# Bidirectional chunked mLSTM layer followed by MLP and gated embedding stage

A Trainium2 kernel in Tile, and a series of changes to it. Each change is traced through the code, then its result is given.

The kernel projects 2048 tokens to keys, queries, values and output gates, the keys, queries and output gates of block 1 (chunks 8 to 15) by seven-product pair jobs in run7, those of block 0 by slab jobs in run, and the values of both blocks by v_jobs, and parks the results in DRAM tiles. Backward steps write a carry for each chunk but the last to cb_d, and a chunk loop then combines scores, forward state and backward carry, normalises, gates and multiplies by w_out; the MLP and the gated embedding stage follow. TensorE multiplies F32R high and low halves into PSUM, ScalarE and VectorE evacuate and do most of the splitting, and SP and GpSimd queues issue most of the DMAs. SBUF tiles rotate through tags H, O and S with fixed slot counts, and the strict engines V, A and TE keep the order of the code from `strict(V, A, TE)` until `strict()` ends that, before `run([v0, vj])`. Waits between engines follow from the recorded accesses to each tile.

## The inputs

The reference program's inputs, by name, type and shape:

~~~text
x: float32 [1, 2048, 1024]
p: float32 [1, 1, 2048, 256]
norm_mix: float32 [1, 1024]
norm_mlp: float32 [1, 1024]
norm_ple: float32 [1, 1024]
norm_final: float32 [1024]
mlstm_w_in: float32 [1, 1024, 3088]
mlstm_b_gates: float32 [1, 4, 4]
mlstm_head_norm: float32 [1, 1024]
mlstm_w_out: float32 [1, 1024, 1024]
pool_w_in: float32 [0, 1024, 1024]
pool_w_grp: float32 [0, 4, 256, 256]
pool_scale: float32 [0, 1024]
pool_w_out: float32 [0, 1024, 1024]
mlp_w1: float32 [1, 1024, 4096]
mlp_w2: float32 [1, 4096, 1024]
ple_w: float32 [1, 256, 1024]
ple_gate_w: float32 [1, 1024, 1024]
ple_gate_b: float32 [1, 1024]
~~~

## The kernel

This version passes the check below. Parts that the changes do not touch are left out, as marked.

~~~python
from contextlib import ExitStack
import concourse.bass as bass
import concourse.tile as tile
from concourse import mybir
from concourse.masks import make_identity
from concourse._compat import with_exitstack
F32 = mybir.dt.float32
F32R = mybir.dt.float32r
AF = mybir.ActivationFunctionType
ALU = mybir.AluOpType
AX = mybir.AxisListType
PSUM = bass.MemoryType.PSUM
DRAM = bass.MemoryType.DRAM
P = 128
S = 2048
D = 1024
KD = D // P
NC = S // P
H = 4
DK = 128
DV = 256
DVE = DV + 1
DVX = DV + 2
DFF = 4096
PLE = 256
EPS = 1e-6
NH = 43
NO = 7
QC, KC, VC, OC, GC = 0, 512, 1024, 2048, 3072
@with_exitstack
def hybrid_mlstm_kernel(
    ctx: ExitStack,
    tc: tile.TileContext,
    x: bass.AP,
    p: bass.AP,
    norm_mix: bass.AP,
    norm_mlp: bass.AP,
    norm_ple: bass.AP,
    norm_final: bass.AP,
# ... lines 40 to 49 left out
):
# ... lines 51 to 53 left out
    const = ctx.enter_context(tc.tile_pool(name="const", bufs=1))
    dram = ctx.enter_context(tc.tile_pool(name="dram", bufs=1, space=DRAM))
    psm = ctx.enter_context(tc.tile_pool(name="psm", bufs=1, space=PSUM))
    sb = ctx.enter_context(tc.tile_pool(name="sb", bufs=1))
    def ps_mm(name):
        return psm.tile([P, 512], F32, tag="mm", bufs=4, name=name)
    def ps_tr(name):
        return psm.tile([P, 512], F32, tag="tr", bufs=3, name=name)
    def ps_s(name):
        return psm.tile([P, 512], F32, tag="s", bufs=1, name=name)
    def Ht(name, shape, dt=F32):
        return sb.tile(shape, dt, tag="H", bufs=NH, name=name)
    def Ot(name, shape, dt=F32):
        return sb.tile(shape, dt, tag="O", bufs=NO, name=name)
    def St(name, shape, dt=F32):
        return sb.tile(shape, dt, tag="S", bufs=6, name=name)
    class Engine:
        def __init__(self, engine):
            self.engine, self.last, self.strict = engine, None, False
        def __getattr__(self, name):
            f = getattr(self.engine, name)
# ... lines 75 to 86 left out
    V, A, G, TE, SP = Engine(nc.vector), Engine(nc.scalar), nc.gpsimd, Engine(nc.tensor), nc.sync
# ... lines 88 to 95 left out
    def act(o_, i_, func, **kw):
        name = "sigmoid" if func == AF.Sigmoid else "exp_ln"
        if name == "exp_ln" and table["set"] != name:
            in_order(lambda: A.preload_act_table_set("natural_log_exp_and_others"))
        table["set"] = name
        in_order(lambda: A.activation(o_, i_, func, **kw))
    in_order(lambda: A.preload_act_table_set("natural_log_exp_and_others"))
    table["set"] = "exp_ln"
    ident = const.tile([P, P], F32, name="ident")
    make_identity(nc, ident)
    ones = const.tile([P, P], F32, name="ones")
    G.memset(ones, 1.0)
    gains = {nm: const.tile([P, KD], F32, name=f"g_{nm}") for nm in ("mix", "hn", "ple")}
    def gain_load(nm, g):
        SP.dma_start(gains[nm], g.rearrange("(k p) -> p k", p=P))
    kq_d = dram.tile([NC, P, 2, H, P], F32, name="kq_d")
    kt_d = dram.tile([NC * P, 4, P], F32, name="kt_d")
    g_d = dram.tile([NC, 16, P], F32, name="g_d")
    v_d = dram.tile([NC, P, D], F32, name="v_d")
    og_d = dram.tile([NC, P, KD, P], F32, name="og_d")
    cb_d = dram.tile([NC, P, 2, H, DVX], F32, name="cb_d")
    h1_d = dram.tile([NC, P, D], F32, name="h1_d")
    nm_d = dram.tile([NC, 2, H, P], F32, name="nm_d")
    in_d = dram.tile([NC, 2, H, P], F32, name="in_d")
    dc_d = dram.tile([P], F32, name="dc_d")
    def weave(main, side):
        n, done = len(main), 0
        for i, f in enumerate(main):
            upto = -(-(i + 1) * len(side) // n)
            for g in side[done:upto]:
                g()
            done = upto
            f()
    def split(hi, lo, src, eng=None):
        A.copy(hi, src)
        (eng or V).tensor_tensor(lo, src, hi.bitcast(F32), op=ALU.subtract)
    def rstd(ss, n, out=None):
        T = lambda nm: sb.tile([P, 8], F32, tag=nm, bufs=3, name=nm)[:, :n]
# ... lines 134 to 143 left out
    def small(nm, bufs=3):
        return sb.tile([P, 8], F32, tag=nm, bufs=bufs, name=nm)
# ... lines 146 to 149 left out
    class Weight:
        def __init__(self, src, shape):
            self.srcs = src if isinstance(src, list) else [src]
            self.shape = shape
        def dma(self, tile_=None):
            self.st = (tile_ or Ht)("wst", self.shape)
            at = 0
            for src in self.srcs:
                n = src.shape[-1]
                SP.dma_start(self.st[..., at:at + n], src)
                at += n
        def prep(self, eng=None, gain=None):
            self.hi = Ht("whi", self.shape, F32R)
            self.lo = Ht("wlo", self.shape, F32R)
            if gain is None:
                split(self.hi, self.lo, self.st, eng)
            else:
                A.activation(self.hi, self.st, AF.Copy, scale=gain)
                V.scalar_tensor_tensor(self.lo, self.st, gain, self.hi.bitcast(F32), op0=ALU.mult, op1=ALU.subtract)
            self.st = None
    def cols_w(w, c0, n=P):
        return Weight(w[:, c0:c0 + n].rearrange("(k p) n -> p k n", p=P), [P, KD, n])
    def rows_w(w, r0):
        return Weight(w[r0:r0 + P, :], [P, D])
    class Job:
        def __init__(self, groups, weights=(), side=()):
            self.groups, self.weights, self.side = groups, list(weights), list(side)
            self.ready = False
            self.at = [[] for _ in self.groups]
    def run(jobs):
        def dma(i):
            if i < len(jobs):
                for w in jobs[i].weights:
                    w.dma()
        for i, j in enumerate(jobs):
            if i == 0 and j.ready:
                dma(1)
            elif i == 0:
                dma(0)
                for w in j.weights:
                    w.prep()
                dma(1)
            dma(i + 2)
            nxt = [w.prep for w in jobs[i + 1].weights] if i + 1 < len(jobs) else []
            if any(j.at):
                for i, g in enumerate(j.groups):
                    for f in j.at[i] + (nxt if i == 0 else []) + [g]:
                        f()
            else:
                weave(j.groups, nxt + j.side)
    class Prep:
        order = staticmethod(lambda z: z.rearrange("p (j t) -> p j t", j=4))
        rows = staticmethod(lambda d, t: d[t])
        def __init__(self, load, gain, raws=None):
            self.load, self.gain = load, gain
            self.raw = raws
            self.hi, self.lo, self.pair = [None] * KD, [None] * KD, []
        def dma(self):
            if self.raw is None:
                self.raw = []
                for j in range(4):
                    t = Ot("raw", [P, D])
                    SP.dma_start(t, self.load(j))
                    self.raw.append(t)
# ... lines 214 to 223 left out
        def scale(self):
            r = rstd(self.ss[:, :4], 4)
            for j in range(4):
                V.tensor_scalar_mul(self.xs[j], self.raw[j], r[:, j:j + 1])
        def tr(self, k):
            pt = ps_tr("pt")
            for j in range(4):
# ... lines 231 to 236 left out
        def dma1(self, j):
            self.raw = self.raw or []
            t = Ot("raw", [P, D])
            SP.dma_start(t, self.load(j))
            self.raw.append(t)
# ... lines 242 to 274 left out
    def shuffle(dst, m, srcs, tile_=Ht):
# ... lines 276 to 278 left out
        for q in range(4):
            G.dma_start(dst[8 * m:8 * m + 8, :, q].rearrange("b i e -> i b e"),
                        y[32 * q:32 * q + 32].rearrange("i b j t -> i b (j t)"))
    def shuffled(src, m, tile_=Ht):
        z = tile_("z", [P, 2, 512])
        SP.dma_start(z, src[8 * m:8 * m + 8].rearrange("(k b) i q e -> (b i) k (q e)", b=4))
        return z
    def by_tile(z):
        return z.rearrange("p (q j t) -> p j q t", q=4, j=4)
# ... lines 288 to 290 left out
    class Early(Prep):
        order = staticmethod(by_tile)
        rows = staticmethod(lambda d, t: by_quad(d, t))
        def __init__(self, load, gain, name):
            super().__init__(load, gain)
            self.d = dram.tile([32, 32, 4, P], F32, name=name)
            self.z = [None] * 4
# ... lines 298 to 309 left out
        def get(self, m):
            self.z[m] = shuffled(self.d, m, Ot)
        def tr(self, k):
            t = Ht("xT", [P, 2, 512], F32R)
            g = self.gain[:, k:k + 1]
# ... lines 315 to 324 left out
    gcol = const.tile([P, P], F32, name="gcol")
    wcol = const.tile([P, P], F32, name="wcol")
    ecol = const.tile([P, P], F32, name="ecol")
    dcb = const.tile([P, P], F32, name="dcb")
    NF = DFF // P
    NQ = S // 256
    SEVEN = [("A11", "B11", 0), ("A12", "B21", 2), ("S2", "T2", 0), ("S1", "T1", 1), ("S3", "T3", 0),
             ("S4", "B22", 1), ("A22", "T4", 0)]
    sub_, add_ = ALU.subtract, ALU.add
    def products(A_, B_, n, after):
        ps = [None] * 3
        def product(i, an, bn, bk):
            def f():
                first = ps[bk] is None
                if first:
                    ps[bk] = (ps_mm, ps_mm, ps_tr)[bk]("p" + "abc"[bk])
                for k in range(n):
                    ah, al = A_.get(an, k)
                    bh, bl = B_.get(bn, k)
                    mm3(ps[bk], ah, al, bh, bl, first and k == 0, k == n - 1, skip_group_check=not first)
                after(i, ps[bk])
            return f
        return [product(i, *s) for i, s in enumerate(SEVEN)]
    def hi_lo(shape):
        n = 1
# ... lines 350 to 355 left out
    class Left:
        single = False
        def __init__(self, n):
            self.n, self.ops = n, {}
        def preps(self, eng, eng2=None):
            n, eng2 = self.n, eng2 or eng
            def alloc():
                if n > 2:
                    self.s = [Ht("sa", [P, 2, n, P]) for _ in range(2)]
                else:
                    t = Ht("sa", [P, 4, n, P])
                    self.s = [t[:, 0:2], t[:, 2:4]]
            def s12():
                alloc()
                (r1, r2), s = self.r, self.s[0]
                eng.tensor_tensor(s[:, 0], r1[:, :, P:], r2[:, :, P:], op=add_)
                eng.tensor_tensor(s[:, 1], s[:, 0], r1[:, :, :P], op=sub_)
            def s34():
                (r1, r2), s = self.r, self.s
                eng2.tensor_tensor(s[1][:, 0], r1[:, :, :P], r1[:, :, P:], op=sub_)
                eng2.tensor_tensor(s[1][:, 1], r2[:, :, :P], s[0][:, 1], op=sub_)
            def op(names, src, cut):
                def f():
                    t = src()
                    hl = hi_lo(t.shape)
                    split(hl[0], hl[1], t)
                    for i, nm in enumerate(names):
                        self.ops[nm] = lambda k, i=i: tuple(cut(x, i, k) for x in hl)
                return f
            by_col = lambda x, i, k: x[:, k, i * P:(i + 1) * P]
            by_row = lambda x, i, k: x[:, i, k]
            one = lambda x, i, k: x[:, k]
            if n > 2 and self.single:
                sums = {"S1": lambda: self.s[0][:, 0], "S2": lambda: self.s[0][:, 1],
                        "S3": lambda: self.s[1][:, 0], "S4": lambda: self.s[1][:, 1]}
                sop = {nm: op([nm], f, one) for nm, f in sums.items()}
                return [[s12, op(["A11"], lambda: self.r[0][:, :, :P], one)],
                        [op(["A12", "A22"], lambda: self.r[1], by_col)],
                        [s34, sop["S2"]], [sop["S1"]], [sop["S3"]], [sop["S4"]]]
            return [s12, op(["A11"], lambda: self.r[0][:, :, :P], by_col),
                    op(["A12", "A22"], lambda: self.r[1], by_col), s34,
                    op(["S1", "S2"], lambda: self.s[0], by_row),
                    op(["S3", "S4"], lambda: self.s[1], by_row)]
        def get(self, nm, k):
            return self.ops[nm](k)
    class LeftW(Left):
        single = True
        def __init__(self, w, c0):
            super().__init__(4)
            self.w, self.c0 = w, c0
        def dma(self):
            self.r = []
            for j in range(2):
                t = Ot("wst", [P, 4, 256])
                SP.dma_start(t, self.w[j * 512:j * 512 + 512, self.c0:self.c0 + 256].rearrange("(k p) n -> p k n", p=P))
                self.r.append(t)
    class Right1:
        def __init__(self):
            self.z, self.ops = {}, {}
        def split(self, nm):
            for m in range(2):
                hl = hi_lo([P, 2, 512])
                split(hl[0], hl[1], self.z[nm, m])
                self.ops[nm, m] = hl
        def get(self, nm, k):
            hi, lo = self.ops[nm, k // 2]
            return hi[:, k % 2], lo[:, k % 2]
    class Job7:
        def __init__(self, left, B_, n, after, prep=None):
            self.left, self.groups = left, products(left, B_, n, after)
            self.prep = left.preps(V) if prep is None else prep
            self.side, self.post = [], [[] for _ in self.groups]
    LEAD = 3
    def run7(jobs, deep=None):
        def dma(i):
            if i < len(jobs):
                jobs[i].left.dma()
        def both(fs):
            def f():
                for h in fs:
                    h()
            return f
        for i, j in enumerate(jobs):
            nx = jobs[i + 1] if i + 1 < len(jobs) else None
            if i == 0:
                dma(1)
            ahead = [t for t in (i + 2, i + 3) if (t == i + 2 and (deep is None or t <= deep)) or
                     (t == i + 3 and deep is not None and t > deep)]
            main = [[g] + p_ for g, p_ in zip(j.groups, j.post)]
            if j.left.single:
                for at, fs in enumerate(j.prep[LEAD:]):
                    main[at][:0] = fs
            nxt = []
            if nx and nx.left.single:
                for at, fs in enumerate(nx.prep[:LEAD]):
                    main[7 - LEAD + at][:0] = fs
            elif nx:
                nxt = nx.prep
            for t in ahead:
                if t < len(jobs):
                    if jobs[t].left.single:
                        main[6].append(jobs[t].left.dma)
                    else:
                        dma(t)
            weave([both(fs) for fs in main], nxt + j.side)
    gt = {}
    def feat_group(w, pr, evac, c0, bank=ps_mm):
        def f():
            ps = bank("psf")
            for k in range(KD):
                mm3(ps, w.hi[:, k], w.lo[:, k], pr.hi[k], pr.lo[k], k == 0, k == KD - 1)
            evac(pr.order(ps), c0)
        return f
    def as_(like, t):
        return t.rearrange("p c (q t) -> p c q t", q=4) if len(like.shape) == 4 else t
    kty = {}
    def store(c, dst, src):
        (SP if c >= 8 else G).dma_start(dst, src)
    def k_shuffle(t, h, c0):
        for m in range(2):
# ... lines 476 to 485 left out
        def f(ps, c0):
            t = St("ev", [P, 4, P])
            tv = as_(ps, t)
            if qk == 0:
                A.activation(tv, ps, AF.Copy, scale=DK ** -0.5)
            else:
                V.tensor_copy(tv, ps)
            store(c0, kq_d[c0:c0 + 4, :, qk, h, :].rearrange("c p t -> p c t"), t)
            if qk == 0:
                k_shuffle(t, h, c0)
        return f
    def o_evac(j):
        def f(ps, c0):
            t = St("ev", [P, 4, P])
            act(as_(ps, t), ps, AF.Sigmoid)
            store(c0, og_d[c0:c0 + 4, :, j, :].rearrange("c p t -> p c t"), t)
        return f
    def slab_job(prs, blk, col, evac, banks=(ps_mm, ps_mm)):
        w = cols_w(w_in, col)
        return Job([feat_group(w, prs[s], evac, blk * 8 + s * 4, banks[s]) for s in range(2)], [w])
    def v_groups(prs, blk, c0, n, ws, nk):
        gate = c0 + n == D
        def group(tt):
            first = blk == 1 and c0 == 0 and tt == 0
            pr, sl = prs[tt // 4], slice((tt % 4) * P, (tt % 4 + 1) * P)
            ps1 = []
            def high():
                ps = ps_mm("psv")[:, :n]
                ps1.append(ps)
                for k in range(KD):
                    for xk in (pr.hi, pr.lo):
                        TE.matmul(ps, xk[k][:, sl], ws[k // nk].hi[:, k % nk], start=k == 0 and xk is pr.hi, stop=False)
            def f():
                ps = ps1[0] if first else ps_mm("psv")[:, :n + 16 * gate]
                if first:
                    for k in range(KD):
                        TE.matmul(ps, pr.hi[k][:, sl], ws[k // nk].lo[:, k % nk], start=False, stop=k == KD - 1)
                else:
                    for k in range(KD):
                        w = ws[k // nk]
                        mm3(ps, pr.hi[k][:, sl], pr.lo[k][:, sl], w.hi[:, k % nk], w.lo[:, k % nk],
                            k == 0, k == KD - 1)
                t = St("ev", [P, 512])[:, :n]
                (A.copy if tt % 2 else V.tensor_copy)(t, ps[:, :n])
                store(blk * 8, pr.rows(v_d, blk * 8 + tt)[..., c0:c0 + n], t)
                if gate:
                    if tt == 0:
                        gt[blk] = sb.tile([P, 8, 16], F32, tag="gt", name="gt")
                    V.tensor_copy(gt[blk][:, tt], ps[:, n:])
# ... lines 535 to 545 left out
    def gate_rows(blk):
        pt = ps_tr("ptg")[:, :P]
        TE.transpose(pt, gt[blk].rearrange("p c g -> p (c g)"), ident)
        t = sb.tile([P, P], F32, tag="gr", name="gr")
# ... lines 550 to 559 left out
    def gate_bias():
        sm = gate_rc["sm"] = sb.tile([P, 16], F32, tag="gsm", name="sm")
# ... lines 562 to 566 left out
    def gate_prep():
# ... lines 568 to 576 left out
        I, F = z(4), z(5)
# ... lines 578 to 598 left out
        rec = sb.tile([64, 3, NC + 1], F32, tag="rec", name="rec")
# ... lines 600 to 644 left out
    def kt_load(c, tile_=St):
        t = tile_("kt", [P, 4, H, 32])
        SP.dma_start(t, kt_d[c * P:(c + 1) * P].rearrange("p a (h j) -> p a h j", h=H))
        return t
# ... lines 649 to 657 left out
    def v_load(c):
        t = Ht("vst", [P, D])
        SP.dma_start(t, v_d[c])
        return t.rearrange("p (h v) -> p h v", h=H)
    def v_split(t, eng=None, m=G):
        r = [Ht("vh", [P, H, DVX], F32R), Ht("vl", [P, H, DVX], F32R)]
        for hl in range(2):
            m.memset(r[hl][:, :, DV:DVX].bitcast(F32), 0.0)
        m.memset(r[0][:, :, DV:DV + 1].bitcast(F32), 1.0)
        split(r[0][:, :, 0:DV], r[1][:, :, 0:DV], t, eng)
        return r
# ... lines 669 to 680 left out
    def bwd_steps(c):
        s = {}
        def load():
            s["kt"] = kt_load(c, Ot)
            s["v"] = v_load(c)
        def one():
            s["vx"] = v_split(s["v"], m=V)
            s["wk"] = wk_of(s["kt"], 1, c)
# ... lines 689 to 695 left out
    ta_d = dram.tile([4, 2, P, 2, 512], F32, name="ta_d")
    class TokensA(Right1):
        def __init__(self, prs):
            super().__init__()
            self.prs = prs
# ... lines 701 to 709 left out
            def store(nm):
                G.dma_start(ta_d[int(nm[1]) - 1, m], s[nm])
# ... lines 712 to 721 left out
                def f():
                    new(nm)
                    for i in range(2):
                        t = s[nm][:, i]
                        if a[0] == "T":
                            for n_, x_ in enumerate(self.parts(b, 2 * m + i)):
                                V.tensor_tensor(t, s[a][:, i] if n_ == 0 else t, x_.bitcast(F32), op=sub_)
                        else:
                            h_, l_ = self.parts(a, 2 * m + i)
                            V.tensor_tensor(t, h_.bitcast(F32), s[b][:, i], op=sub_)
                            V.tensor_tensor(t, t, l_.bitcast(F32), op=add_)
                    store(nm)
# ... lines 734 to 739 left out
    def pair_job(B_, blk, col, finish, scale=None):
        e = {}
        def after(i, ps):
            t = St("ev", [P, 512])
            if i in (0, 2, 3, 6):
                if scale is None:
                    A.copy(t, ps)
                else:
                    A.activation(t, ps, AF.Copy, scale=scale)
                if i < 6:
                    e[i] = t
                else:
                    finish(t, 1, 0)
            else:
                t = e.pop({1: 0, 4: 3, 5: 2}[i])
                if scale is None:
                    V.tensor_tensor(t, ps, t, op=add_)
                else:
                    V.scalar_tensor_tensor(t, ps, scale, t, op0=ALU.mult, op1=add_)
                finish(t, *{1: (0, 0), 4: (1, 1), 5: (0, 1)}[i])
        left = LeftW(w_in, col)
        return Job7(left, B_, 4, after)
    def kq_pair(B_, blk, qk, hp):
        yy = {}
        def finish(t, i, l):
            h, c0 = 2 * hp + i, blk * 8 + 4 * l
            t = t.rearrange("p (c t) -> p c t", c=4)
            SP.dma_start(kq_d[c0:c0 + 4, :, qk, h, :].rearrange("c p t -> p c t"), t)
            if qk:
                return
            if l not in yy:
                yy[l] = [Ht("y", [P, 2, 8, 2, 32]), 0]
            y = yy[l][0]
            for m in range(2):
                V.transpose(y[:, m, :, i, :], t[:, 2 * m:2 * m + 2].rearrange("p c (b i) -> p (c b) i", i=32))
            yy[l][1] += 1
            if yy[l][1] == 2:
                for m in range(2):
                    for a in range(4):
                        G.dma_start(kt_d[(c0 + 2 * m) * P:(c0 + 2 * m + 2) * P, a, 64 * hp:64 * hp + 64].rearrange("(b i) e -> i b e", i=32),
                                    y[32 * a:32 * a + 32, m].rearrange("i b h j -> i b (h j)"))
        return pair_job(B_, blk, (QC if qk else KC) + hp * 256, finish, None if qk else DK ** -0.5)
    def o_pair(B_, blk, jp):
        def finish(t, i, l):
            j, c0 = 2 * jp + i, blk * 8 + 4 * l
            act(t, t, AF.Sigmoid)
            SP.dma_start(og_d[c0:c0 + 4, :, j, :].rearrange("c p t -> p c t"), t.rearrange("p (c t) -> p c t", c=4))
        return pair_job(B_, blk, OC + jp * 256, finish)
    wo = [rows_w(w_out, k * P) for k in range(KD)]
    def wo_prep(k):
        wo[k].prep(None, gains["hn"][:, k:k + 1])
    class Chunk:
        Cf = Cs = None
        ss, nss = None, H
        def __init__(self, c):
            self.c, self.cb = c, None
        def dma(self):
            c = self.c
            self.kq = Ht("kq", [P, 2, H, P])
            SP.dma_start(self.kq, kq_d[c])
            self.mb = Ht("mb", [P, 2, H, P])
            SP.dma_start(self.mb, nm_d[c].partition_broadcast(P))
            self.ib = Ht("ib", [P, 2, H, P])
            SP.dma_start(self.ib, in_d[c].partition_broadcast(P))
        def dma1(self):
            c = self.c
            self.v = v_load(c)
            self.kt = kt_load(c)
        def dma_c(self):
            if self.c < NC - 1:
                self.cb = [Ht(nm, [P, H, DVX], F32R) for nm in ("Chi", "Clo")]
                with tc.issue_after(self.sel.ins):
                    for i in range(2):
                        G.dma_start(self.cb[i], cb_d[self.c, :, i].bitcast(F32R))
        def split_v(self):
            self.vx = v_split(self.v, V)
        def dma2(self):
            c = self.c
            self.og = Ot("og", [P, KD, P])
            SP.dma_start(self.og, og_d[c])
            self.xt = Ot("xt", [P, D])
            SP.dma_start(self.xt, x[c * P:(c + 1) * P, :])
        def scores(self):
            self.pS = ps_s("pS")
            for h in range(H):
                TE.matmul(self.pS[:, h * P:(h + 1) * P], self.kq[:, 0, h], self.kq[:, 1, h], start=True, stop=True)
        def pre(self):
            for d in range(2):
                G.tensor_tensor(self.ib[:, d], self.kq[:, 1], self.ib[:, d], op=ALU.mult)
        def exps(self):
            for d in range(2):
                for h in range(H):
                    i = d * 64 + h * NC + self.c
                    act(self.mb[:, d, h], self.mb[:, d, h], AF.Exp, bias=gcol[:, i:i + 1])
                sgn = 1 if d == 0 else -1
                self.sel = G.affine_select(out=self.mb[:, d], in_=self.mb[:, d], pattern=[[0, H], [sgn, P]],
                                           compare_op=ALU.is_ge, fill=0.0, base=0, channel_multiplier=-sgn)
            self.dma_c()
        def weights(self):
            self.pT = [Ht("pTh", [P, 2, H, P], F32R), Ht("pTl", [P, 2, H, P], F32R)]
            for d in range(2):
                V.tensor_tensor(self.mb[:, d], self.pS.rearrange("p (h t) -> p h t", h=H), self.mb[:, d], op=ALU.mult)
                A.copy(self.pT[0][:, d], self.mb[:, d])
            for d in range(2):
                V.tensor_tensor(self.pT[1][:, d], self.mb[:, d], self.pT[0][:, d].bitcast(F32), op=ALU.subtract)
            self.nt = [None, None]
        def q_split(self):
            self.qs = [Ht("qsh", [P, 2, H, P], F32R), Ht("qsl", [P, 2, H, P], F32R)]
            split(self.qs[0], self.qs[1], self.ib, G)
        def wk_split(self):
            if self.c < NC - 1:
                self.wk = wk_of(self.kt, 0, self.c)
        def nums(self, d):
            C = Chunk.Cs if d == 0 else self.cb
            self.nt[d] = Ht("nt", [P, H, DVE])
            for h in range(H):
                pn = ps_mm("pn")[:, :DVX]
                mm3(pn, self.pT[0][:, d, h], self.pT[1][:, d, h], self.vx[0][:, h], self.vx[1][:, h], True, C is None)
                if C is not None:
                    mm3(pn, self.qs[0][:, d, h], self.qs[1][:, d, h], C[0][:, h], C[1][:, h], False, True)
                A.copy(self.nt[d][:, h], pn[:, :DVE])
        def state(self):
# ... lines 862 to 910 left out
    hid_d = dram.tile([NQ, P, 2, NF // 2, 256], F32, name="hid_d")
    x0_d = dram.tile([2, KD, P, 512], F32, name="x0_d")
    tz_d = dram.tile([4, 2, P, 2, 512], F32, name="tz_d")
    class Left1(LeftW):
        def __init__(self, f):
            super().__init__(w1, f * 256)
    class Left2(Left):
        def __init__(self, q, p0, n):
            super().__init__(n)
            self.q, self.p0 = q, p0
        def dma(self):
            n, p0 = self.n, self.p0
            if n > 2:
                self.r = []
                for c in range(2):
                    t = Ht("hst", [P, n, 256])
                    SP.dma_start(t, hid_d[self.q, :, c, p0:p0 + n])
                    self.r.append(t)
            else:
                t = Ht("hst", [P, 2, n, 256])
                self.r = [t[:, 0], t[:, 1]]
                SP.dma_start(t, hid_d[self.q, :, :, p0:p0 + n])
    class Right2:
        def __init__(self, p):
            self.p, self.ops = p, {}
        def dma(self):
            self.r = []
            for j in range(2):
                t = Ht("wst", [P, 2, 512])
                SP.dma_start(t, w2[(2 * self.p + j) * P:(2 * self.p + j + 1) * P, :].rearrange("p (l n) -> p l n", l=2))
                self.r.append(t)
        def preps(self):
# ... lines 943 to 947 left out
            def t34():
# ... lines 949 to 951 left out
                V.tensor_tensor(t[1][:, 1], r2[:, 0], t[0][:, 1], op=sub_)
            def op(names, src):
                def f():
                    t = src()
                    hl = hi_lo(t.shape)
                    split(hl[0], hl[1], t)
                    for i, nm in enumerate(names):
                        self.ops[nm] = tuple(x[:, i] if len(names) > 1 else x for x in hl)
                return f
# ... lines 961 to 963 left out
        def __init__(self, pairs):
            self.pairs = pairs
        def get(self, nm, k):
            return self.pairs[k].ops[nm]
    class Tokens0(Right1):
        rows = staticmethod(lambda d, t: d[t])
        def steps(self, t):
# ... lines 971 to 977 left out
            def norm(chunk):
                s["xs"] = Ht("xs", [P, D])
                V.scalar_tensor_tensor(s["xs"], s["raw"], chunk.rh[:, H:H + 1], rowc["mlp"], op0=ALU.mult, op1=ALU.mult)
            def tr():
                z = Ot("zt", [P, KD, P])
                for g4 in range(2):
# ... lines 984 to 991 left out
        def zload(self, nm):
            j, l = int(nm[1]) - 1, int(nm[2]) - 1
            for m in range(2):
# ... lines 995 to 997 left out
                self.z[nm, m] = t
        def sums(self, nm):
            z = self.z
            for m in range(2):
# ... lines 1002 to 1019 left out
    class Tokens1(Right1):
        rows = staticmethod(by_quad)
        def __init__(self):
            super().__init__()
            self.e = [Early_row(lambda j, s=s: h1_d[8 + s * 4 + j], None, f"mlp{s}_d") for s in range(2)]
        def at(self, nm, m, tile_=Ht):
            return shuffled(self.e[int(nm[2]) - 1].d, 2 * (int(nm[1]) - 1) + m, tile_)
        def sums(self, m):
            s = {}
            def load():
# ... lines 1030 to 1095 left out
    class Early_p:
        def __init__(self, t0):
            self.t0 = t0
            self.d = dram.tile([8, 32, 4, P], F32, name=f"p{t0}_d")
        def dma(self):
            self.raw = Ht("praw", [P, 4, PLE])
            if self.t0 >= NC // 2:
                SP.dma_start(self.raw, p[self.t0 * P:(self.t0 + 4) * P, :].rearrange("(j t) n -> t j n", t=P))
            else:
                for j in range(4):
                    SP.dma_start(self.raw[:, j], by_quad(p.rearrange("(c t) n -> c t n", t=P), self.t0 + j))
# ... lines 1107 to 1114 left out
    class Early_h:
        def __init__(self, t0):
            self.d = dram.tile([32, 32, 4, 64], F32, name=f"h2{t0}_d")
# ... lines 1118 to 1130 left out
    class Tok:
        def __init__(self, t, pt, e):
            self.t, self.pt, self.e = t, pt, e
# ... lines 1134 to 1136 left out
        def norm(self):
            ss, self.r = small("ss1"), small("rt", 4)[:, 0:1]
            A.activation(Ht("jn", [P, D]), self.h2, AF.Square, scale=1.0 / 32.0, accum_out=ss[:, 0:1])
            rstd(ss[:, :1], 1, self.r)
        def tr(self, i):
            if i == 0:
                self.hi, self.lo = Ht("xTh", [P, KD, P], F32R), Ht("xTl", [P, KD, P], F32R)
# ... lines 1144 to 1186 left out
    def x_tile(t):
        return x[t * P:(t + 1) * P, :]
    pa = {1: [Prep(lambda j, s=s: x_tile(8 + s * 4 + j), gains["mix"]) for s in range(2)],
          0: [Early(lambda j, s=s: x_tile(s * 4 + j), gains["mix"], f"mix{s}_d") for s in range(2)]}
    jobs = {}
    seq = []
    for b in (1, 0):
        jobs[b, "v"] = v_jobs(pa[b], b)
        if b == 1:
            continue
        jobs[b, "k"] = [slab_job(pa[b], b, KC + h * P, kq_evac(0, h)) for h in range(H)]
        jobs[b, "q"] = [slab_job(pa[b], b, QC + h * P, kq_evac(1, h), (ps_mm, (ps_tr, ps_mm)[b])) for h in range(H)]
        jobs[b, "o"] = [slab_job(pa[b], b, OC + j * P, o_evac(j)) for j in range(KD)]
    o, q = jobs[0, "o"], jobs[0, "q"]
    qa = Job([j.groups[0] for j in q], [w for j in q for w in j.weights])
    qb = Job([j.groups[1] for j in q])
    fin = Job([], o[6].weights + o[7].weights)
    xa = TokensA(pa[1])
    kp, qp, op_ = [[f(xa, 1, *x_) for x_ in xs_] for f, xs_ in (
        (kq_pair, [(0, 0), (0, 1)]), (kq_pair, [(1, 0), (1, 1)]), (o_pair, [(0,), (1,), (2,), (3,)]))]
    pairs1 = kp + qp + op_
    seq = [jobs[0, "v"][1], jobs[0, "v"][0]] + jobs[0, "k"] + o[:6] + [qa, fin]
    strict(V, A, TE)
    v0 = jobs[1, "v"][0]
    v0.ready = True
    p0 = pa[1][0]
    p0.dma1(0)
    row1 = Ht("row1", [P, D])[0:1]
    SP.dma_start(row1, norm_mix[0].unsqueeze(0))
    halves = [slice(n * 512, (n + 1) * 512) for n in range(2)]
    rowc["mix"] = []
    for sl in halves:
        pb_ = ps_mm("prow")
        TE.matmul(pb_, ones[0:1], row1[:, sl], start=True, stop=True)
        rowc["mix"].append((pb_, sl))
    v0.weights[0].dma()
    p0.dma1(1)
    for w in v0.weights[1:]:
        w.dma()
    p0.dma1(2)
# ... lines 1227 to 1231 left out
    rowc["mix"] = [(row, slice(0, D))]
    v0.weights[0].prep()
    p0.tr1(0)
    v0.weights[1].prep()
    v0.weights[2].prep()
    p0.norm1(1)
    v0.weights[3].prep()
    v0g = list(v0.groups)
    v0g[0]()
# ... lines 1241 to 1248 left out
    gain_load("mix", norm_mix[0])
    gain_load("hn", head_norm[0])
    p0.tr1(2)
    p0.norm1(3)
# ... lines 1253 to 1280 left out
    for i, fs in enumerate(([w0[0].prep, w0[1].prep] + t0[:2], t0[2:6], t0[6:] + [w0[2].prep, lambda: w0[3].dma(Ot)], t1[:2] + [lambda: w0[4].dma(Ot)],
                            t1[2:], [w0[3].prep], [w0[4].prep])):
        f2.post[i] += fs
    u1, u0 = jobs[0, "v"]
    u0.groups = [lambda: weave(u0g[:4], pa[0][1].trs())] + (u0g := list(u0.groups))[4:9] + [
        lambda: gate_rows(0)] + u0g[9:10] + [gate_prep] + u0g[10:]
    bw = []
    for c in range(NC - 1, 0, -1):
        bw.append(bwd_steps(c))
    steps = [bw[0][0]]
    for i, s in enumerate(bw):
        nl = bw[i + 1][0] if i + 1 < len(bw) else (lambda: None)
        steps += [lambda s=s, nl=nl: (nl(), s[1]()), s[2]]
    o = jobs[0, "o"]
    u1g = list(u1.groups)
    u1.groups = [u1g[0], steps[0], u1g[1], lambda: gate_col("w", wcol), u1g[2], steps[1], u1g[3],
                 lambda: weave(u1g[4:], [steps[2], lambda: (gate_col("g", gcol), gate_col("em", ecol))] + steps[3:8])]
    slots = [j.at[i] for j in jobs[0, "k"][:3] + o[:6] + [qa] for i in range(2)]
    for i in (4, 10, 16):
        slots[i:i] = [slots[i]]
    for at, f in zip(slots, steps[8:]):
        at.append(f)
    assert len(slots) == len(steps) - 8
    ch = [Chunk(c) for c in range(NC)]
    ORDER = "n0 d1 s e T S p1 q n1 d2 k w sl m v d o0 o1 me".split()
    def step(c, nm):
        nx = ch[c + 1] if c + 1 < NC else None
        n2 = ch[c + 2] if c + 2 < NC else None
        f = {"d2": ch[c].dma2, "n0": lambda: ch[c].nums(0), "n1": lambda: ch[c].nums(1), "s": ch[c].state,
             "sl": ch[c].state_lo, "m": ch[c].norm, "me": ch[c].norm_end}
        if c > 0:
            f |= {"o0": lambda: ch[c - 1].out(0), "o1": lambda: ch[c - 1].out(1), "T": ch[c - 1].transposes}
        if nx:
            f |= {"d1": nx.dma1, "S": nx.scores, "k": nx.wk_split, "e": nx.exps, "w": nx.weights,
                  "q": nx.q_split, "v": nx.split_v}
            f |= {"p1": nx.pre}
        if n2:
            f |= {"d": n2.dma, "p": n2.pre}
        return f.get(nm, lambda: None)
    TR = (
        "D1 a0 D c0 o6a a1 o6b o7a v0 p0 S0 a2 o7b b0 c1 e0 d_ S k0 w0 a3 q0 b1 c2 p_ a4 n0 c3 e s d1 d2 sl k w a5 "
        "n1 v b2 q m d c4 a6 me b3 c5 p a7").split()
    z = ch[0]
    tr = {"o6a": o[6].groups[0], "o6b": o[6].groups[1], "o7a": o[7].groups[0], "o7b": o[7].groups[1], "D": z.dma, "D1": z.dma1, "p0": z.pre, "v0": z.split_v,
          "e0": z.exps, "S0": z.scores, "k0": z.wk_split, "w0": z.weights, "q0": z.q_split,
          "d_": ch[1].dma, "p_": ch[1].pre}
    tr |= {f"b{i}": g for i, g in enumerate(qb.groups)}
    tr |= {f"a{i}": w.dma for i, w in enumerate(wo)} | {f"c{i}": lambda i=i: wo_prep(i) for i in range(KD)}
    fin.groups = [tr[nm] if nm in tr else step(0, nm) for nm in TR]
    run([v0, vj])
    run7(pairs1)
    jobs[0, "v"][1].ready = True
    run(seq)
    x0, x1 = Tokens0(), Tokens1()
    up = [[up_job(b, (x0, x1)[b], f) for f in range(NF // 2)] for b in range(2)]
    def row_load(nm, src):
        rowc[nm] = Ht(f"row_{nm}", [P, D])
        SP.dma_start(rowc[nm], src.partition_broadcast(P))
    XC = 5
    tp = {c: x0.steps(c - XC) for c in range(XC, XC + 8)}
    tp[XC][0] = lambda f=tp[XC][0]: (row_load("mlp", norm_mlp[0]), f())
    ORDER_1 = "n0 d1 s e T c6 S n1 d2 k w c7 q sl m v d o0 o1 me".split()
    ORDER_X = "n0 d1 s e xq T S p1 q n1 xt d2 k xl w sl m v d o0 o1 me xn".split()
    for c in range(1, NC - 1):
        for nm in ORDER_X if {c, c - 1, c - 2} & set(tp) else ORDER if c > 1 else ORDER_1:
            if nm == "xl" and c in tp:
                tp[c][0]()
            elif nm == "xq" and c - 1 in tp:
                if c - 1 > XC:
                    tp[c - 1][1](ch[c])
            elif nm == "xn" and c - 1 in tp:
                tp[c - 1][2](ch[c])
            elif nm == "xt" and c - 2 in tp:
                tp[c - 2][3]()
            elif nm in ("c6", "c7"):
                wo_prep(int(nm[1]))
            elif nm[0] != "x":
                if nm == "sl" and c - 1 == XC:
                    tp[XC][1](ch[c])
                step(c, nm)()
    TAIL = "d2 W n1 Z1 Z3 T n0 Z2 Z4 o0 m me P1 X1 o1 P2 T15 U3 U1 X2 U2 X3".split()
    l = ch[NC - 1]
    u0 = up[0][0]
    extra = {"T15": l.transposes, "W": u0.left.dma,
             "P1": lambda: [f() for fs in u0.prep[:2] for f in fs], "P2": lambda: [f() for fs in u0.prep[2:LEAD] for f in fs],
             "X1": lambda: x0.split("B11"), "X2": lambda: x0.split("B21"), "X3": lambda: x0.split("T2")}
    extra |= {f"Z{i}": lambda nm=nm: x0.zload(nm) for i, nm in ((1, "B11"), (2, "B21"), (3, "B12"), (4, "B22"))}
    extra |= {f"U{i}": lambda i=i: x0.sums(f"T{i}") for i in (1, 2, 3)}
    for nm in TAIL:
        extra[nm]() if nm in extra else step(NC - 1, nm)()
    order = [bn for _, bn, _ in SEVEN]
    for i, nm in enumerate(order[3:]):
        u0.post[i].append(lambda nm=nm: x0.split(nm))
    u0.post[1].insert(0, lambda: x0.sums("T4"))
    u0.post[0][:0] = [lambda: l.out(0), lambda: l.out(1)]
    side = [lambda: row_load("mlp", norm_mlp[0])] + [f for e in x1.e for f in e.early()]
    side += [f for m in range(2) for f in x1.sums(m)]
    for i, f in enumerate(side):
        up[0][1 + i * 12 // len(side)].side.append(f)
    lastu = up[0][-1]
    up[0][-2].side += [lambda: x1.zload(order[0]), lambda: x1.zload(order[1])]
    for i, nm in enumerate(order):
        lastu.post[i].append(lambda nm=nm: x1.split(nm))
        if i + 2 < 7:
            lastu.post[i].insert(0, lambda nm=order[i + 2]: x1.zload(nm))
    ENTER = [0, 0, 4, 8, 10, 13, 16, 19, 21, 24, 27, 29, 32, 35, 40, 40]
    pairs = [Right2(i) for i in range(NF // 2)]
# ... lines 1388 to 1390 left out
    for i in range(2, NF // 2):
        e0, e1 = ENTER[i - 1], ENTER[i]
        if i >= NF // 2 - 2:
            e0, e1 = (35, 38) if i == NF // 2 - 2 else (38, 40)
        down[max(e0 - 1, 0)].side.append(pairs[i].dma)
        steps = pairs[i].preps()
        for j, f in enumerate(steps):
            down[e0 + j * (e1 - e0) // len(steps)].side.append(f)
    for pr in pairs[:2]:
        up[1][-2].side.append(pr.dma)
        up[1][-1].side += pr.preps()
    pp = [Early_p(t) for t in (0, 4, 8, 12)]
# ... lines 1403 to 1419 left out
    for t in range(NC):
# ... lines 1421 to 1423 left out
        if t == 0:
# ... lines 1425 to 1428 left out
            pg1 = toks[t].pg
            wpl[0].prep()
            wpl[1].prep()
            toks[t].pg = pg0
        g, i = t // 4 + 1, t % 4
# ... lines 1434 to 1449 left out
        if t % 2 and t + 4 < NC:
            for m in range(2):
                eh[t // 2 + 2].put(m, (toks[t + 3].h2, toks[t + 4].h2))
        if t % 2 == 0 and t >= 2 and t + 2 < NC:
            eh[t // 2 + 1].get()
    toks[NC - 1].fin()
_INS = ["x", "p", "norm_mix", "norm_mlp", "norm_ple", "norm_final", "mlstm_w_in", "mlstm_b_gates",
        "mlstm_head_norm", "mlstm_w_out", "mlp_w1", "mlp_w2", "ple_w", "ple_gate_w", "ple_gate_b"]
def kernel(**inputs):
    import numpy as _np
    import concourse.bacc as _bacc
    from concourse.bass_utils import run_bass_kernel_spmd as _run
    nc = _bacc.Bacc("TRN2", target_bir_lowering=False, num_devices=1, dynamic_dma_scratch_size=4096)
    arrays, args = {}, []
    for name in _INS:
        a = _np.ascontiguousarray(inputs[name])
        arrays[f"in_{name}"] = a
        args.append(nc.dram_tensor(f"in_{name}", a.shape, mybir.dt.from_np(a.dtype), kind="ExternalInput").ap())
    o = nc.dram_tensor("out_0", (1, S, D), F32, kind="ExternalOutput").ap()
    with tile.TileContext(nc) as tc:
        hybrid_mlstm_kernel(tc, *args, o)
    r = _run(nc, [arrays], core_ids=[0])
    return r.results[0]["out_0"]
~~~

## The check

Each version is built for the chip and then run in the instruction-level simulator with its race detector on. The run must end, and the outputs must be finite and agree with the reference within bounds. A version can fail by a data race (a PSUM bank conflict among them), a semaphore race, a deadlock, NaN or inf, wrong values, a read of memory that it has not written, or a refusal by the build. The simulator fills memory that was never written with NaN and refuses most reads of bytes that still belong to an earlier tile. Tile gives a tile its slot at its first write; tiles of one tag take their slots in the order in which the code first writes them, while other ready work may be reordered; a deadlock over slots is found when the kernel is built.

## Change 1, to the kernel above

This one passes the check and is taken as given; some later changes start from it.

~~~diff
--- before.py
+++ after.py
@@ -454,7 +454,7 @@
             for t in ahead:
                 if t < len(jobs):
                     if jobs[t].left.single:
-                        main[6].append(jobs[t].left.dma)
+                        main[7 - LEAD].append(jobs[t].left.dma)
                     else:
                         dma(t)
             weave([both(fs) for fs in main], nxt + j.side)
~~~

## Change 2, to the kernel above

~~~diff
--- before.py
+++ after.py
@@ -386,12 +386,13 @@
             by_row = lambda x, i, k: x[:, i, k]
             one = lambda x, i, k: x[:, k]
             if n > 2 and self.single:
-                sums = {"S1": lambda: self.s[0][:, 0], "S2": lambda: self.s[0][:, 1],
-                        "S3": lambda: self.s[1][:, 0], "S4": lambda: self.s[1][:, 1]}
-                sop = {nm: op([nm], f, one) for nm, f in sums.items()}
-                return [[s12, op(["A11"], lambda: self.r[0][:, :, :P], one)],
-                        [op(["A12", "A22"], lambda: self.r[1], by_col)],
-                        [s34, sop["S2"]], [sop["S1"]], [sop["S3"]], [sop["S4"]]]
+                raw = lambda j, i: lambda: self.r[j][:, :, i * P:(i + 1) * P]
+                src = {"A11": raw(0, 0), "A12": raw(1, 0), "A22": raw(1, 1), "S1": lambda: self.s[0][:, 0],
+                       "S2": lambda: self.s[0][:, 1], "S3": lambda: self.s[1][:, 0], "S4": lambda: self.s[1][:, 1]}
+                ops = [[op([an], src[an], one)] for an, _, _ in SEVEN]
+                ops[0].insert(0, s12)
+                ops[2].insert(0, s34)
+                return ops
             return [s12, op(["A11"], lambda: self.r[0][:, :, :P], by_col),
                     op(["A12", "A22"], lambda: self.r[1], by_col), s34,
                     op(["S1", "S2"], lambda: self.s[0], by_row),
@@ -783,6 +784,7 @@
         def finish(t, i, l):
             j, c0 = 2 * jp + i, blk * 8 + 4 * l
             act(t, t, AF.Sigmoid)
+            V.tensor_scalar_mul(t, t, gains["hn"][:, j:j + 1])
             SP.dma_start(og_d[c0:c0 + 4, :, j, :].rearrange("c p t -> p c t"), t.rearrange("p (c t) -> p c t", c=4))
         return pair_job(B_, blk, OC + jp * 256, finish)
     wo = [rows_w(w_out, k * P) for k in range(KD)]
~~~

The change prepares each left operand of a single-type job in its own step, splitting A22 apart from A12, and multiplies o_pair's output gate by gains["hn"]. Two things are to be checked: whether the head-norm gain reaches each token's output exactly once across o_pair, o_evac and wo_prep, and whether self.r[1] stays valid until the A22 split has read it.

`wo_prep(k)` passes `gains["hn"][:, k:k + 1]` to `Weight.prep`, which scales row 128k+p of w_out. `c0` to `c5` in `TR` and `c6`, `c7` in `ORDER_1` cover all eight row blocks, and these weights serve every token. The added line in `o_pair` multiplies gate feature 128j+p by the same gain. The four `o_pair` jobs have blk 1, so j runs over 0 to 7 and `c0` is 8 or 12: chunks 8 to 15, tokens 1024 to 2047. `o_evac`, which serves block 0, has no such line. Block 0 therefore carries the gain once, while in block 1 a scaled gate feature meets the scaled row of w_out and the gain enters squared.

The new list has seven steps. The first three run in the preceding job, and `S1`, `S3`, `S4` and `A22` open `main[0]` to `main[3]`. The load of job i+2 comes at the end of `main[6]` and binds another object's `self.r`. During `main[3]` the pairs hold `self.r[1]` and job i+1's two tiles, three of seven slots, so the `A22` split reads valid data. The squared gain alone spoils tokens 1024 to 2047.

Verdict: it gives wrong values.

Result: the version gave wrong values.

~~~text
output 0 (1, 2048, 1024): relative error 2.056e-02 (under 2e-2 is asked for); farthest at (0, 1476, 712): 2.6782069206237793 for 1.9932680130004883
~~~

## Change 3, on top of change 1

~~~diff
--- before.py
+++ after.py
@@ -386,12 +386,13 @@
             by_row = lambda x, i, k: x[:, i, k]
             one = lambda x, i, k: x[:, k]
             if n > 2 and self.single:
-                sums = {"S1": lambda: self.s[0][:, 0], "S2": lambda: self.s[0][:, 1],
-                        "S3": lambda: self.s[1][:, 0], "S4": lambda: self.s[1][:, 1]}
-                sop = {nm: op([nm], f, one) for nm, f in sums.items()}
-                return [[s12, op(["A11"], lambda: self.r[0][:, :, :P], one)],
-                        [op(["A12", "A22"], lambda: self.r[1], by_col)],
-                        [s34, sop["S2"]], [sop["S1"]], [sop["S3"]], [sop["S4"]]]
+                raw = lambda j, i: lambda: self.r[j][:, :, i * P:(i + 1) * P]
+                src = {"A11": raw(0, 0), "A12": raw(1, 0), "A22": raw(1, 1), "S1": lambda: self.s[0][:, 0],
+                       "S2": lambda: self.s[0][:, 1], "S3": lambda: self.s[1][:, 0], "S4": lambda: self.s[1][:, 1]}
+                ops = [[op([an], src[an], one)] for an, _, _ in SEVEN]
+                ops[0].insert(0, s12)
+                ops[2].insert(0, s34)
+                return ops
             return [s12, op(["A11"], lambda: self.r[0][:, :, :P], by_col),
                     op(["A12", "A22"], lambda: self.r[1], by_col), s34,
                     op(["S1", "S2"], lambda: self.s[0], by_row),
@@ -498,6 +499,7 @@
         def f(ps, c0):
             t = St("ev", [P, 4, P])
             act(as_(ps, t), ps, AF.Sigmoid)
+            V.tensor_scalar_mul(t, t, gains["hn"][:, j:j + 1])
             store(c0, og_d[c0:c0 + 4, :, j, :].rearrange("c p t -> p c t"), t)
         return f
     def slab_job(prs, blk, col, evac, banks=(ps_mm, ps_mm)):
@@ -783,16 +785,15 @@
         def finish(t, i, l):
             j, c0 = 2 * jp + i, blk * 8 + 4 * l
             act(t, t, AF.Sigmoid)
+            V.tensor_scalar_mul(t, t, gains["hn"][:, j:j + 1])
             SP.dma_start(og_d[c0:c0 + 4, :, j, :].rearrange("c p t -> p c t"), t.rearrange("p (c t) -> p c t", c=4))
         return pair_job(B_, blk, OC + jp * 256, finish)
     wo = [rows_w(w_out, k * P) for k in range(KD)]
-    def wo_prep(k):
-        wo[k].prep(None, gains["hn"][:, k:k + 1])
     class Chunk:
         Cf = Cs = None
         ss, nss = None, H
         def __init__(self, c):
-            self.c, self.cb = c, None
+            self.c = c
         def dma(self):
             c = self.c
             self.kq = Ht("kq", [P, 2, H, P])
@@ -805,6 +806,7 @@
             c = self.c
             self.v = v_load(c)
             self.kt = kt_load(c)
+            self.cb = None
         def dma_c(self):
             if self.c < NC - 1:
                 self.cb = [Ht(nm, [P, H, DVX], F32R) for nm in ("Chi", "Clo")]
@@ -1325,7 +1327,7 @@
           "e0": z.exps, "S0": z.scores, "k0": z.wk_split, "w0": z.weights, "q0": z.q_split,
           "d_": ch[1].dma, "p_": ch[1].pre}
     tr |= {f"b{i}": g for i, g in enumerate(qb.groups)}
-    tr |= {f"a{i}": w.dma for i, w in enumerate(wo)} | {f"c{i}": lambda i=i: wo_prep(i) for i in range(KD)}
+    tr |= {f"a{i}": w.dma for i, w in enumerate(wo)} | {f"c{i}": w.prep for i, w in enumerate(wo)}
     fin.groups = [tr[nm] if nm in tr else step(0, nm) for nm in TR]
     run([v0, vj])
     run7(pairs1)
@@ -1353,7 +1355,7 @@
             elif nm == "xt" and c - 2 in tp:
                 tp[c - 2][3]()
             elif nm in ("c6", "c7"):
-                wo_prep(int(nm[1]))
+                wo[int(nm[1])].prep()
             elif nm[0] != "x":
                 if nm == "sl" and c - 1 == XC:
                     tp[XC][1](ch[c])
~~~

The change splits left operands one per step, moves the gains["hn"] scaling from wo_prep to the stored output gates, and moves the self.cb = None assignment from Chunk.__init__ to dma1. Two things are to be checked: whether self.cb holds dma_c's tiles at nums(1) for every chunk below NC - 1, and whether self.r[1] stays valid until the A22 split has read it.

`exps` ends with `self.dma_c()`, which binds `self.cb` to the `Chi` and `Clo` tiles; `dma1` now ends with `self.cb = None`. In `ORDER`, `ORDER_1` and `ORDER_X`, `d1` precedes `e`, so chunks 2 to 14 are cleared first and loaded afterwards. Chunk 0 has `D1` at the head of `TR` and `e0` later. Chunk 1 is served by `step(0, ...)` inside `TR`, where the text reads `e s d1`. Its `exps` binds the two tiles, and its `dma1` then replaces them by `None`.

When `step(1, "n1")` runs `nums(1)`, `C = Chunk.Cs if d == 0 else self.cb` yields `None`. The first `mm3` closes the accumulation, and the product of `self.qs` with the carry from `cb_d[1]` is skipped for all four heads. Chunk 1 is below `NC - 1`, so tokens 128 to 255 lose the contribution of every chunk after them.

`self.r[1]` is last read by `A22` at the front of its own job's `main[3]`. The next load comes at the end of `main[4]` and binds another object, with four of seven O slots held by the pairs. That place is in order; chunk 1's lost carry makes the values wrong.

Verdict: it gives wrong values.

Result: the version gave wrong values.

~~~text
output 0 (1, 2048, 1024): relative error 2.995e-02 (under 2e-2 is asked for); farthest at (0, 254, 688): 2.0055699348449707 for -0.14099004864692688
~~~

## Change 4, on top of change 1

~~~diff
--- before.py
+++ after.py
@@ -498,6 +498,7 @@
         def f(ps, c0):
             t = St("ev", [P, 4, P])
             act(as_(ps, t), ps, AF.Sigmoid)
+            V.tensor_scalar_mul(t, t, gains["hn"][:, j:j + 1])
             store(c0, og_d[c0:c0 + 4, :, j, :].rearrange("c p t -> p c t"), t)
         return f
     def slab_job(prs, blk, col, evac, banks=(ps_mm, ps_mm)):
@@ -783,6 +784,7 @@
         def finish(t, i, l):
             j, c0 = 2 * jp + i, blk * 8 + 4 * l
             act(t, t, AF.Sigmoid)
+            V.tensor_scalar_mul(t, t, gains["hn"][:, j:j + 1])
             SP.dma_start(og_d[c0:c0 + 4, :, j, :].rearrange("c p t -> p c t"), t.rearrange("p (c t) -> p c t", c=4))
         return pair_job(B_, blk, OC + jp * 256, finish)
     wo = [rows_w(w_out, k * P) for k in range(KD)]
@@ -1325,7 +1327,7 @@
           "e0": z.exps, "S0": z.scores, "k0": z.wk_split, "w0": z.weights, "q0": z.q_split,
           "d_": ch[1].dma, "p_": ch[1].pre}
     tr |= {f"b{i}": g for i, g in enumerate(qb.groups)}
-    tr |= {f"a{i}": w.dma for i, w in enumerate(wo)} | {f"c{i}": lambda i=i: wo_prep(i) for i in range(KD)}
+    tr |= {f"a{i}": w.dma for i, w in enumerate(wo)} | {f"c{i}": w.prep for i, w in enumerate(wo)}
     fin.groups = [tr[nm] if nm in tr else step(0, nm) for nm in TR]
     run([v0, vj])
     run7(pairs1)
@@ -1353,7 +1355,7 @@
             elif nm == "xt" and c - 2 in tp:
                 tp[c - 2][3]()
             elif nm in ("c6", "c7"):
-                wo_prep(int(nm[1]))
+                wo[int(nm[1])].prep()
             elif nm[0] != "x":
                 if nm == "sl" and c - 1 == XC:
                     tp[XC][1](ch[c])
~~~

The change multiplies the output gates by gains["hn"] in o_evac and o_pair before they are stored, and prepares the wo weights without that gain. Two things are to be checked: whether every token's output carries the head-norm gain exactly once, with column j matching the features of t, and whether each tensor_scalar_mul falls between the Sigmoid's write of t and the store to og_d.

`gains["hn"]` is head_norm laid out as `"(k p) -> p k"`, so column j holds features 128j to 128j+127. In `o_evac(j)` the slab starts at `OC + j * P`, and partition p of t is feature 128j+p. In `o_pair` the pair starts at `OC + jp * 256` and `j = 2 * jp + i` selects its half. Block 0 gets eight `o_evac` jobs with `c0` 0 and 4; block 1 gets four `o_pair` jobs with `c0` 8 and 12, so all 16 chunks of `og_d` are covered once. `c0` to `c7` now call `prep()` with `gain=None`, which splits w_out unscaled. The factor moved from row 128j+p of w_out to the gate feature that meets it, and each token has it once.

In both functions `act` writes t with Sigmoid, `V.tensor_scalar_mul(t, t, ...)` reads and rewrites t, and the DMA to `og_d` reads t. All three name one tile, so each access waits for the one before it, on SP for block 1 and on GpSimd for block 0. `gain_load("hn", head_norm[0])` stands before `run7(pairs1)` and `run(seq)`, and the recorded read of `gains["hn"]` waits for that load.

Verdict: it passes the check.

Result: the version passed the check.

## Change 5, on top of change 4

~~~diff
--- before.py
+++ after.py
@@ -24,7 +24,7 @@
 DFF = 4096
 PLE = 256
 EPS = 1e-6
-NH = 43
+NH = 39
 NO = 7
 QC, KC, VC, OC, GC = 0, 512, 1024, 2048, 3072
 @with_exitstack
@@ -386,12 +386,13 @@
             by_row = lambda x, i, k: x[:, i, k]
             one = lambda x, i, k: x[:, k]
             if n > 2 and self.single:
-                sums = {"S1": lambda: self.s[0][:, 0], "S2": lambda: self.s[0][:, 1],
-                        "S3": lambda: self.s[1][:, 0], "S4": lambda: self.s[1][:, 1]}
-                sop = {nm: op([nm], f, one) for nm, f in sums.items()}
-                return [[s12, op(["A11"], lambda: self.r[0][:, :, :P], one)],
-                        [op(["A12", "A22"], lambda: self.r[1], by_col)],
-                        [s34, sop["S2"]], [sop["S1"]], [sop["S3"]], [sop["S4"]]]
+                raw = lambda j, i: lambda: self.r[j][:, :, i * P:(i + 1) * P]
+                src = {"A11": raw(0, 0), "A12": raw(1, 0), "A22": raw(1, 1), "S1": lambda: self.s[0][:, 0],
+                       "S2": lambda: self.s[0][:, 1], "S3": lambda: self.s[1][:, 0], "S4": lambda: self.s[1][:, 1]}
+                ops = [[op([an], src[an], one)] for an, _, _ in SEVEN]
+                ops[0].insert(0, s12)
+                ops[2].insert(0, s34)
+                return ops
             return [s12, op(["A11"], lambda: self.r[0][:, :, :P], by_col),
                     op(["A12", "A22"], lambda: self.r[1], by_col), s34,
                     op(["S1", "S2"], lambda: self.s[0], by_row),
@@ -784,17 +785,14 @@
         def finish(t, i, l):
             j, c0 = 2 * jp + i, blk * 8 + 4 * l
             act(t, t, AF.Sigmoid)
-            V.tensor_scalar_mul(t, t, gains["hn"][:, j:j + 1])
             SP.dma_start(og_d[c0:c0 + 4, :, j, :].rearrange("c p t -> p c t"), t.rearrange("p (c t) -> p c t", c=4))
         return pair_job(B_, blk, OC + jp * 256, finish)
     wo = [rows_w(w_out, k * P) for k in range(KD)]
-    def wo_prep(k):
-        wo[k].prep(None, gains["hn"][:, k:k + 1])
     class Chunk:
         Cf = Cs = None
         ss, nss = None, H
         def __init__(self, c):
-            self.c, self.cb = c, None
+            self.c = c
         def dma(self):
             c = self.c
             self.kq = Ht("kq", [P, 2, H, P])
@@ -807,12 +805,11 @@
             c = self.c
             self.v = v_load(c)
             self.kt = kt_load(c)
-        def dma_c(self):
-            if self.c < NC - 1:
+            self.cb = None
+            if c < NC - 1:
                 self.cb = [Ht(nm, [P, H, DVX], F32R) for nm in ("Chi", "Clo")]
-                with tc.issue_after(self.sel.ins):
-                    for i in range(2):
-                        G.dma_start(self.cb[i], cb_d[self.c, :, i].bitcast(F32R))
+                for i in range(2):
+                    G.dma_start(self.cb[i], cb_d[c, :, i].bitcast(F32R))
         def split_v(self):
             self.vx = v_split(self.v, V)
         def dma2(self):
@@ -834,9 +831,8 @@
                     i = d * 64 + h * NC + self.c
                     act(self.mb[:, d, h], self.mb[:, d, h], AF.Exp, bias=gcol[:, i:i + 1])
                 sgn = 1 if d == 0 else -1
-                self.sel = G.affine_select(out=self.mb[:, d], in_=self.mb[:, d], pattern=[[0, H], [sgn, P]],
-                                           compare_op=ALU.is_ge, fill=0.0, base=0, channel_multiplier=-sgn)
-            self.dma_c()
+                G.affine_select(out=self.mb[:, d], in_=self.mb[:, d], pattern=[[0, H], [sgn, P]],
+                                compare_op=ALU.is_ge, fill=0.0, base=0, channel_multiplier=-sgn)
         def weights(self):
             self.pT = [Ht("pTh", [P, 2, H, P], F32R), Ht("pTl", [P, 2, H, P], F32R)]
             for d in range(2):
@@ -1213,7 +1209,7 @@
     v0.ready = True
     p0 = pa[1][0]
     p0.dma1(0)
-    row1 = Ht("row1", [P, D])[0:1]
+    row1 = const.tile([1, D], F32, name="row1")
     SP.dma_start(row1, norm_mix[0].unsqueeze(0))
     halves = [slice(n * 512, (n + 1) * 512) for n in range(2)]
     rowc["mix"] = []
@@ -1461,7 +1457,7 @@
     import numpy as _np
     import concourse.bacc as _bacc
     from concourse.bass_utils import run_bass_kernel_spmd as _run
-    nc = _bacc.Bacc("TRN2", target_bir_lowering=False, num_devices=1, dynamic_dma_scratch_size=4096)
+    nc = _bacc.Bacc("TRN2", target_bir_lowering=False, num_devices=1)
     arrays, args = {}, []
     for name in _INS:
         a = _np.ascontiguousarray(inputs[name])
~~~

The change sets NH to 39, splits left operands one per step, drops o_pair's gain multiply and wo_prep, loads self.cb in dma1, moves row1 to const and uses the default DMA scratch size. Two things are to be checked: whether tokens of both blocks receive gains["hn"] exactly once, and whether 39 slots of tag H admit the first-write order with self.cb taken in dma1.

In the version it starts from, the only head-norm factors are the two `tensor_scalar_mul` lines, in `o_evac` and in `o_pair`; `c0` to `c7` already call `prep()` without a gain, and `wo_prep` is a definition that nothing in `tr` or the `c6`/`c7` branch calls. This diff deletes the line in `o_pair` and keeps the one in `o_evac`. `o_evac` serves `jobs[0, "o"]`, chunks 0 to 7. The gates of chunks 8 to 15 come from `o_pair(xa, 1, ...)` with `c0` 8 and 12. Tokens 0 to 1023 carry the gain once, and tokens 1024 to 2047 never receive it.

The largest printed H tile is `[P, H, DVX]`, 4128 bytes, so four slots fewer free 16,512 bytes. The Trainium skill, "SBUF — State Buffer", gives the descriptor scratch as 16 KiB, 12,288 bytes above the former 4096; `row1` in const adds 4096, 16,384 in all. The bytes fit. `NH` and `dma1` govern when `Chi` and `Clo` get slots, not what is multiplied into a gate, so the missing gain leaves block 1 wrong.

Verdict: it gives wrong values.

Result: the version gave wrong values.

~~~text
output 0 (1, 2048, 1024): relative error 2.048e-02 (under 2e-2 is asked for); farthest at (0, 1213, 487): -0.29658442735671997 for 0.5482006072998047
~~~

## Change 6, on top of change 4

~~~diff
--- before.py
+++ after.py
@@ -24,7 +24,7 @@
 DFF = 4096
 PLE = 256
 EPS = 1e-6
-NH = 43
+NH = 39
 NO = 7
 QC, KC, VC, OC, GC = 0, 512, 1024, 2048, 3072
 @with_exitstack
@@ -386,12 +386,13 @@
             by_row = lambda x, i, k: x[:, i, k]
             one = lambda x, i, k: x[:, k]
             if n > 2 and self.single:
-                sums = {"S1": lambda: self.s[0][:, 0], "S2": lambda: self.s[0][:, 1],
-                        "S3": lambda: self.s[1][:, 0], "S4": lambda: self.s[1][:, 1]}
-                sop = {nm: op([nm], f, one) for nm, f in sums.items()}
-                return [[s12, op(["A11"], lambda: self.r[0][:, :, :P], one)],
-                        [op(["A12", "A22"], lambda: self.r[1], by_col)],
-                        [s34, sop["S2"]], [sop["S1"]], [sop["S3"]], [sop["S4"]]]
+                raw = lambda j, i: lambda: self.r[j][:, :, i * P:(i + 1) * P]
+                src = {"A11": raw(0, 0), "A12": raw(1, 0), "A22": raw(1, 1), "S1": lambda: self.s[0][:, 0],
+                       "S2": lambda: self.s[0][:, 1], "S3": lambda: self.s[1][:, 0], "S4": lambda: self.s[1][:, 1]}
+                ops = [[op([an], src[an], one)] for an, _, _ in SEVEN]
+                ops[0].insert(0, s12)
+                ops[2].insert(0, s34)
+                return ops
             return [s12, op(["A11"], lambda: self.r[0][:, :, :P], by_col),
                     op(["A12", "A22"], lambda: self.r[1], by_col), s34,
                     op(["S1", "S2"], lambda: self.s[0], by_row),
@@ -454,7 +455,7 @@
             for t in ahead:
                 if t < len(jobs):
                     if jobs[t].left.single:
-                        main[7 - LEAD].append(jobs[t].left.dma)
+                        main[6].append(jobs[t].left.dma)
                     else:
                         dma(t)
             weave([both(fs) for fs in main], nxt + j.side)
@@ -498,7 +499,6 @@
         def f(ps, c0):
             t = St("ev", [P, 4, P])
             act(as_(ps, t), ps, AF.Sigmoid)
-            V.tensor_scalar_mul(t, t, gains["hn"][:, j:j + 1])
             store(c0, og_d[c0:c0 + 4, :, j, :].rearrange("c p t -> p c t"), t)
         return f
     def slab_job(prs, blk, col, evac, banks=(ps_mm, ps_mm)):
@@ -788,13 +788,11 @@
             SP.dma_start(og_d[c0:c0 + 4, :, j, :].rearrange("c p t -> p c t"), t.rearrange("p (c t) -> p c t", c=4))
         return pair_job(B_, blk, OC + jp * 256, finish)
     wo = [rows_w(w_out, k * P) for k in range(KD)]
-    def wo_prep(k):
-        wo[k].prep(None, gains["hn"][:, k:k + 1])
     class Chunk:
         Cf = Cs = None
         ss, nss = None, H
         def __init__(self, c):
-            self.c, self.cb = c, None
+            self.c = c
         def dma(self):
             c = self.c
             self.kq = Ht("kq", [P, 2, H, P])
@@ -807,12 +805,11 @@
             c = self.c
             self.v = v_load(c)
             self.kt = kt_load(c)
-        def dma_c(self):
-            if self.c < NC - 1:
+            self.cb = None
+            if c < NC - 1:
                 self.cb = [Ht(nm, [P, H, DVX], F32R) for nm in ("Chi", "Clo")]
-                with tc.issue_after(self.sel.ins):
-                    for i in range(2):
-                        G.dma_start(self.cb[i], cb_d[self.c, :, i].bitcast(F32R))
+                for i in range(2):
+                    G.dma_start(self.cb[i], cb_d[c, :, i].bitcast(F32R))
         def split_v(self):
             self.vx = v_split(self.v, V)
         def dma2(self):
@@ -834,9 +831,8 @@
                     i = d * 64 + h * NC + self.c
                     act(self.mb[:, d, h], self.mb[:, d, h], AF.Exp, bias=gcol[:, i:i + 1])
                 sgn = 1 if d == 0 else -1
-                self.sel = G.affine_select(out=self.mb[:, d], in_=self.mb[:, d], pattern=[[0, H], [sgn, P]],
-                                           compare_op=ALU.is_ge, fill=0.0, base=0, channel_multiplier=-sgn)
-            self.dma_c()
+                G.affine_select(out=self.mb[:, d], in_=self.mb[:, d], pattern=[[0, H], [sgn, P]],
+                                compare_op=ALU.is_ge, fill=0.0, base=0, channel_multiplier=-sgn)
         def weights(self):
             self.pT = [Ht("pTh", [P, 2, H, P], F32R), Ht("pTl", [P, 2, H, P], F32R)]
             for d in range(2):
@@ -1213,7 +1209,7 @@
     v0.ready = True
     p0 = pa[1][0]
     p0.dma1(0)
-    row1 = Ht("row1", [P, D])[0:1]
+    row1 = const.tile([1, D], F32, name="row1")
     SP.dma_start(row1, norm_mix[0].unsqueeze(0))
     halves = [slice(n * 512, (n + 1) * 512) for n in range(2)]
     rowc["mix"] = []
@@ -1461,7 +1457,7 @@
     import numpy as _np
     import concourse.bacc as _bacc
     from concourse.bass_utils import run_bass_kernel_spmd as _run
-    nc = _bacc.Bacc("TRN2", target_bir_lowering=False, num_devices=1, dynamic_dma_scratch_size=4096)
+    nc = _bacc.Bacc("TRN2", target_bir_lowering=False, num_devices=1)
     arrays, args = {}, []
     for name in _INS:
         a = _np.ascontiguousarray(inputs[name])
~~~

The change sets NH to 39, splits left operands one per step and loads them ahead at group 6, drops o_evac's gain multiply, loads self.cb in dma1, moves row1 to const and uses default DMA scratch. Two things are to be checked: whether 39 slots of tag H admit the first-write order with self.cb taken in dma1, and whether both blocks' tokens receive gains["hn"] exactly once.

`dma1` now takes `vst` and then `Chi` and `Clo`, so in `ORDER` the two carry tiles are first written at `d1` instead of `e`. Both are read by `nums(1)` of the same chunk, and chunk 15 keeps `self.cb = None`. The largest printed H tile is `[P, H, DVX]`, 4128 bytes: four slots fewer free 16,512, against 4096 for `row1` and 12,288 for a scratch of 16 KiB instead of 4096 bytes. The space suffices. This place governs when tiles receive slots; the numbers are decided at the other.

The version it starts from multiplies the gates by `gains["hn"]` in `o_evac` and `o_pair`, and prepares every `wo` weight by `prep()` with `gain=None`. The diff deletes the `o_evac` line and leaves the `o_pair` line. `o_pair` is built with blk 1 and stores chunks 8 to 15. `o_evac` is the evacuation of `jobs[0, "o"]`, with `c0` 0 and 4, and now stores the bare Sigmoid. `wo_prep`, also deleted, was no longer called. Tokens 1024 to 2047 carry the gain once, while tokens 0 to 1023 reach w_out without head_norm, so their outputs are wrong.

Verdict: it gives wrong values.

Result: the version gave wrong values.

~~~text
output 0 (1, 2048, 1024): relative error 2.032e-02 (under 2e-2 is asked for); farthest at (0, 553, 856): 0.7157700061798096 for -0.09351783990859985
~~~
